# A change to a kernel

A Trainium2 kernel in Tile for eight cores. Each change is traced through the code before it is run; then its result is given, and at the end why.

## The inputs

From the reference program:

~~~python
D_MODEL = 2048
BATCH = 1
SEQ = 512
DEPTH = 1
HG_HEADS = 8
HG_HEAD_DIM = 128
HG_WIDTH = HG_HEADS * HG_HEAD_DIM
ML_HEADS = 4
ML_QK_DIM = 128
ML_V_DIM = 256
ML_QK_WIDTH = ML_HEADS * ML_QK_DIM
ML_V_WIDTH = ML_HEADS * ML_V_DIM
ML_CONV = 4
CHUNK = 64
D_FF = 5632
FFN_CONV = 3
EPS = 1e-6
SPLIT_SIZES = (HG_WIDTH, HG_WIDTH, HG_WIDTH, HG_WIDTH, 2 * ML_QK_WIDTH, ML_V_WIDTH, ML_V_WIDTH, ML_HEADS, ML_HEADS, D_MODEL, D_MODEL)
IN_WIDTH = sum(SPLIT_SIZES)
FG_OFFSET = sum(SPLIT_SIZES[:8])
kernel_name = "hybrid_hgrn2_mlstm_convffn_block"
_drawn_inputs = setup_float32
def setup_float32(seed: int = 0) -> dict:
    key = jax.random.key(0)
    ks = jax.random.split(key, 24)
    f32 = jnp.float32
    def nrm(k, shape, scale):
        return jax.random.normal(k, shape, f32) * scale
    def gains(k, shape):
        return 1.0 + nrm(k, shape, 0.05)
    b_in = nrm(ks[6], (DEPTH, IN_WIDTH), 0.02)
    b_in = b_in.at[:, FG_OFFSET:FG_OFFSET + ML_HEADS].add(jnp.linspace(3.0, 6.0, ML_HEADS, dtype=f32))
    return {
        "x": nrm(ks[0], (BATCH, SEQ, D_MODEL), 1.0),
        "norm_mix_pre": gains(ks[1], (DEPTH, D_MODEL)),
        "norm_mix_post": gains(ks[2], (DEPTH, D_MODEL)),
        "norm_ffn_pre": gains(ks[3], (DEPTH, D_MODEL)),
        "norm_ffn_post": gains(ks[4], (DEPTH, D_MODEL)),
        "w_in": nrm(ks[5], (DEPTH, D_MODEL, IN_WIDTH), D_MODEL ** -0.5),
        "b_in": b_in,
        "hg_lb_logits": nrm(ks[7], (DEPTH + 1, HG_WIDTH), 0.1),
        "hg_norm": gains(ks[8], (DEPTH, HG_WIDTH)),
        "ml_conv_w": nrm(ks[9], (DEPTH, ML_CONV, 2 * ML_QK_WIDTH), ML_CONV ** -0.5),
        "ml_conv_b": nrm(ks[10], (DEPTH, 2 * ML_QK_WIDTH), 0.02),
        "ml_norm": gains(ks[11], (DEPTH, ML_V_WIDTH)),
        "w_up_a": nrm(ks[12], (DEPTH, HG_WIDTH, D_MODEL), HG_WIDTH ** -0.5),
        "w_up_b": nrm(ks[13], (DEPTH, ML_V_WIDTH, D_MODEL), ML_V_WIDTH ** -0.5),
        "w_out": nrm(ks[14], (DEPTH, D_MODEL, D_MODEL), D_MODEL ** -0.5),
        "ffn_w_gate": nrm(ks[15], (DEPTH, D_MODEL, D_FF), D_MODEL ** -0.5),
        "ffn_w_up": nrm(ks[16], (DEPTH, D_MODEL, D_FF), D_MODEL ** -0.5),
        "ffn_conv_w": nrm(ks[17], (DEPTH, FFN_CONV, D_FF), FFN_CONV ** -0.5),
        "ffn_conv_b": nrm(ks[18], (DEPTH, D_FF), 0.02),
        "ffn_w_down": nrm(ks[19], (DEPTH, D_FF, D_MODEL), D_FF ** -0.5),
    }
def setup_float32(seed=0):
    import zlib
    import numpy as np
    out = dict(_drawn_inputs(seed))
    spreads = {}
    factors = {'hg_lb_logits': 6.629, 'ml_conv_b': 6.63, 'ffn_conv_b': 4.901}
    for name, (base, spread) in spreads.items():
        noise = np.random.default_rng([zlib.crc32(name.encode()), seed]).standard_normal(out[name].shape)
        drawn = base * np.exp(spread * noise) if base else spread * noise
        out[name] = __import__('jax').numpy.asarray(drawn.astype(out[name].dtype))
    for name, factor in factors.items():
        out[name] = (out[name] * factor).astype(out[name].dtype)
    return out
def setup_inputs():
    return {k: jnp.asarray(v).astype(jnp.bfloat16) for k, v in setup_float32(0).items()}
~~~

## The kernel

This version passes the check below. Parts that the changes do not touch are left out, as marked.

~~~python
import numpy as np
from concourse import bass, mybir
BF = mybir.dt.bfloat16
F32 = mybir.dt.float32
ALU = mybir.AluOpType
ACT = mybir.ActivationFunctionType
AX = mybir.AxisListType
ALL = ("core_a", "core_b", "hbm")
EPS = 1e-6
D = 2048
T = 512
H = 256
K1 = 1024
def input_shard_spec():
    return {
        "norm_mix_post": (None, ALL),
        "norm_ffn_pre": (None, ALL),
        "norm_ffn_post": (None, ALL),
        "hg_lb_logits": (None, ALL),
        "hg_norm": (None, ALL),
        "ml_norm": (None, ALL),
        "w_up_a": (None, None, ALL),
# ... lines 23 to 30 left out
def _tables():
    i = np.arange(128)
    le = (i[:, None] <= i[None, :])
    maskbig = np.where(le, 0.0, 1e4)
    hgmask = (le & (i[:, None] // 64 == i[None, :] // 64)).astype(np.float64)
    sel = np.zeros((8, 16))
    for r in range(8):
        sel[r, 0:8] = (np.arange(8) // 2 == r // 2)
        sel[r, 8:12] = (np.arange(4) == r // 2)
        sel[r, 12:16] = (np.arange(4) == r // 2)
    big = np.concatenate([le.astype(np.float64), maskbig, hgmask], axis=1)
    return np.eye(128, dtype=np.float32), big.astype(np.float32), sel.astype(np.float32)
def kernel(tc, ins, outs):
    nc = tc.nc
    V, S, PE, G, SP = nc.vector, nc.scalar, nc.tensor, nc.gpsimd, nc.sync
# ... lines 46 to 49 left out
    sel_d = nc.inline_tensor(sel_np, name="tab_sel")
    x_d = ins["x"][0]
    win = ins["w_in"][0].rearrange("(k p) n -> p k n", p=128)
    bin_ = ins["b_in"][0]
    GROUPS = [list(range(8))]
    with (
        tc.sbuf_pool(name="P", bufs=1) as P,
        tc.sbuf_pool(name="C", bufs=1) as C,
        tc.psum_pool(name="ps", bufs=4) as PS,
        tc.manual_schedule(),
    ):
        def at(off_k, shape, dt, name):
            return P.tile(shape, dt, name=name, offset=int(off_k * K1))
        def region(lo, hi):
            pos = [lo * K1]
            def alloc(shape, dt, name):
                n = int(np.prod(shape[1:])) * (4 if dt == F32 else 2)
                t = P.tile(shape, dt, name=name, offset=int(pos[0]))
                pos[0] += -(-n // 32) * 32
                assert pos[0] <= hi * K1, name
                return t
            return alloc
        xt = [at(4 * j, [128, D], BF, f"x{j}") for j in range(4)]
        Wiv = at(16, [128, 16, 264], BF, "Wiv")
        Wqk = at(24.5, [128, 16, 128], BF, "Wqk")
        Wf = at(28.5, [128, 16, 128], BF, "Wf")
        Wq = at(32.5, [128, 16, 128], BF, "Wq")
        Wga = at(40, [128, 16, 256], BF, "Wga")
        Wog = at(48, [128, 16, 256], BF, "Wog")
        Wgb = at(56, [128, 16, 256], BF, "Wgb")
        hT = at(64, [128, 16, T], BF, "hT")
        qkrec = at(80, [128, 8, T], BF, "qkrec")
        Wfu = at(88.5, [128, 16, 640], BF, "Wfu")
        yrec = at(111, [128, 8, 2, T], BF, "yrec")
        Wua = at(127, [128, 8, 256], BF, "Wua")
        Wub = at(131, [128, 8, 256], BF, "Wub")
        mrec = at(135, [128, 8, 2, T], BF, "mrec")
        u_a = at(160, [128, 8, 2, H], BF, "u_a")
        junk = at(152, [128, D], BF, "junk")
        xo = at(156, [128, 4, 256], BF, "xo")
        sgf = at(152, [128, T], F32, "sgf")
        kk = at(154, [128, T], F32, "kk")
        expb = at(168, [128, T], F32, "expb")
        Mbc = at(170, [128, T], F32, "Mbc")
        Dt = at(172, [128, 4, 128], F32, "Dt")
        hn = at(174, [128, 4, 128], F32, "hn")
        bcum = at(170, [128, T], F32, "bcum")
        expn = at(158, [128, T], F32, "expn")
        RX = region(0, 16)
        RU = region(176, 190.6)
        RV = region(36.5, 40)
        ident_f = C.tile([128, 128], F32, name="ident_f")
        big = C.tile([128, 384], F32, name="big")
        tri, maskbig = big[:, 0:128], big[:, 128:256]
        ident = C.tile([128, 128], BF, name="ident")
        ones_bf = C.tile([128, 128], BF, name="ones_bf")
        hgmask = C.tile([128, 128], mybir.dt.uint16, name="hgmask")
        ones_f = C.tile([128, 128], F32, name="ones_f")
        mhalf = C.tile([128, 8], F32, name="mhalf")
        epsc = C.tile([128, 1], F32, name="epsc")
        sel = C.tile([128, 16], F32, name="sel")
        prow1 = C.tile([38, 128], BF, name="prow1")
        prowf = at(172, [4, 704], BF, "prowf")
        pf = C.tile([128, 80], F32, name="pf")
        bivb = C.tile([128, 520], BF, name="bivb")
        g3b = C.tile([128, 256], BF, name="g3b")
        ld = lambda dst, src: SP.dma_start(out=dst, in_=src)
        ld(xt[0][:], x_d[0:128, :])
        ld(xt[1][:], x_d[128:256, :])
        b1 = ins["b_in"][0:1, :]
        pid = SP.partition_id()
        head = pid // 2
        qkoff = (pid // 2) * 128 + (pid % 2) * 512
        paced = []
        def big_ld(dst, src, depth=2):
            i = SP.dma_start(out=dst, in_=src)
            if len(paced) >= depth:
                tc.add_manual_dep(i.ins, paced[-depth].ins.name,
                                  mybir.DependencyInfo(mybir.DependencyClass.Sync, mybir.DependencyReason.DATA))
            paced.append(i)
        wcol = lambda dst, off, n: big_ld(dst, win[:, :, bass.ds(off, n)])
        kview = lambda n, lo, hi: ins[n][0].rearrange("(k p) n -> p k n", p=128)[:, :, lo:hi]
        S.dma_start(out=ident_f[:], in_=id_d[:, :])
        S.dma_start(out=prow1[0:16, :], in_=ins["norm_mix_pre"][0].rearrange("(k p) -> k p", p=128))
        wcol(Wga[:], pid * 256 + 7176, 256)
        ld(xt[2][:], x_d[256:384, :])
        ld(xt[3][:], x_d[384:512, :])
        bg = bin_[7176:11272].rearrange("(m r p) -> m r p", m=2, p=128)
        for m in range(2):
            ld(prow1[22 + 2 * m:24 + 2 * m, :], bg[m, bass.ds(pid * 2, 2), :])
        ld(prow1[20:21, :], b1[:, bass.ds(qkoff + 4096, 128)])
        ld(prow1[21:22, :], ins["ml_conv_b"][0:1, bass.ds(qkoff, 128)])
        ld(prow1[26:30, :], ins["ml_conv_w"][0][:, bass.ds(qkoff, 128)])
        b4 = bin_[0:4096].rearrange("(m h p) -> m h p", m=4, p=128)
        ld(prow1[16:20, :], b4[:, bass.ds(pid, 1), :].rearrange("m o p -> m (o p)"))
        wcol(Wqk[:], qkoff + 4096, 128)
        ld(prow1[30:32, :], ins["hg_lb_logits"][:, :])
        ld(prow1[32:33, :], ins["hg_norm"][:, :])
        ld(prow1[33:34, :], ins["ml_norm"][:, :])
        ld(prow1[34:36, :], ins["norm_mix_post"][0].rearrange("(b p) -> b p", p=128))
        ld(prow1[36:38, :], ins["norm_ffn_pre"][0].rearrange("(b p) -> b p", p=128))
        wcol(Wf[:], pid * 128 + 1024, 128)
        ld(xo[:], x_d.rearrange("(j p) d -> p j d", p=128)[:, :, bass.ds(pid * 256, 256)])
        ld(prowf[0:3, :], ins["ffn_conv_w"][0])
        ld(prowf[3:4, :], ins["ffn_conv_b"][0:1, :])
        ld(bivb[:, 0:128], b1[:, bass.ds(pid * 128 + 2048, 128)].broadcast_to([128, 128]))
        wcol(Wiv[:, :, 0:128], pid * 128 + 2048, 128)
        ld(bivb[:, 128:256], b1[:, bass.ds(pid * 128 + 5120, 128)].broadcast_to([128, 128]))
        ld(bivb[:, 256:264], b1[:, 7168:7176].broadcast_to([128, 8]))
        ld(Wiv[:, :, 256:264], win[:, :, 7168:7176])
        wcol(Wiv[:, :, 128:256], pid * 128 + 5120, 128)
        wcol(Wq[:], pid * 128, 128)
        ld(sel[:], sel_d[bass.ds(pid, 1), :].broadcast_to([128, 16]))
        ld(big[:], big_d[:, :])
        wcol(Wog[:, :, 0:128], pid * 128 + 6144, 128)
        ld(bivb[:, 264:392], b1[:, bass.ds(pid * 128 + 6144, 128)].broadcast_to([128, 128]))
        ld(bivb[:, 392:520], b1[:, bass.ds(pid * 128 + 3072, 128)].broadcast_to([128, 128]))
        wcol(Wog[:, :, 128:256], pid * 128 + 3072, 128)
        ld(g3b[:], ins["norm_ffn_post"][0:1, :].broadcast_to([128, 256]))
        V.memset(ones_bf[:], 1.0)
        V.memset(ones_f[:], 1.0)
        V.memset(mhalf[:], -0.5)
        V.memset(epsc[:], EPS)
        V.tensor_copy(ident[:], ident_f[:])
        def rsq(dst, src, n, scale):
            V.tensor_scalar(dst, src, scale, EPS, ALU.mult, ALU.add)
            G.tensor_tensor(out=dst, in0=dst, in1=mhalf[:, 0:n], op=ALU.pow)
        nsem = [0]
        def send(cc, dst, src):
            sem = cc.sems[nsem[0]]
            nsem[0] += 1
            inc = cc.remote_dma_broadcast_einops(dst, src, remote_sem=sem, repeat="R p f -> S p R f")
            cc.wait_inc(sem, inc, acquire=[dst])
        hsl = [slice(0, H), slice(H, T)]
        ssr = [C.tile([128, 8, 2], F32, name=f"ssr{i}") for i in range(2)]
        strec = [C.tile([128, 8, 6], F32, name=f"strec{i}") for i in range(2)]
        hqb = C.tile([128, 1], F32, name="hqb")
        ssx = C.tile([128, 4], F32, name="ssx")
        sga = C.tile([128, 2, T], BF, name="sga")
        sgb = C.tile([128, 2, T], BF, name="sgb")
        xoT = C.tile([128, 2, T], BF, name="xoT")
        uu = [u_a, None]
        W1 = region(0, 16)
        def mm16(p, W, c0, n0, n1, k0=0, k1=16):
            for k in range(k0, k1):
                PE.matmul(p[:], W[:, k, c0:c0 + 128], hT[:, k, n0:n1], start=(k == 0), stop=(k == 15))
        def proj(W, c0, n0, n1, tag="mm"):
            p = PS.tile([128, n1 - n0], F32, name="pp", tag=tag)
            mm16(p, W, c0, n0, n1)
            return p
        def gate_half(W, dst, col, hh):
            for b in range(2):
                p = proj(W, b * 128, hh * H, (hh + 1) * H)
                S.activation(dst[:, b, hsl[hh]], p[:], ACT.Sigmoid, bias=pf[:, col + b:col + b + 1])
        qab = {}
        def up_part(hh, b):
            sl = hsl[hh]
            qa = PS.tile([128, H], F32, name="qa", tag="mm")
            for r in range(8):
                PE.matmul(qa[:], Wua[:, r, b * 128:(b + 1) * 128], yrec[:, r, 0, sl], start=(r == 0), stop=(r == 7))
            qb = PS.tile([128, H], F32, name="qb", tag="mm")
            for r in range(8):
                PE.matmul(qb[:], Wub[:, r, b * 128:(b + 1) * 128], yrec[:, r, 1, sl], start=(r == 0), stop=(r == 7))
            qab[hh, b] = qa, qb
        def up_merge(cc, hh, b):
            sl = hsl[hh]
            qa, qb = qab[hh, b]
            i = 2 * hh + b
            V.tensor_tensor(m1[b][:], qa[:], sga[:, b, sl], ALU.mult)
            V.tensor_tensor(m2[b][:], qb[:], sgb[:, b, sl], ALU.mult)
            V.tensor_tensor(mg[i][:], m1[b][:], m2[b][:], ALU.add)
            send(cc, mrec[:, :, b, sl], mg[i][:])
        def wout_half(cc, hh):
            sl = hsl[hh]
            for b in range(2):
                p = PS.tile([128, H], F32, name="pmo", tag="mm")
                for i in range(16):
                    bb, r = i // 8, i % 8
                    PE.matmul(p[:], Wout[:, 2 * r + bb, b * 128:(b + 1) * 128], mrec[:, r, bb, sl],
                              start=(i == 0), stop=(i == 15))
                g1c = pf[:, 34 + b:35 + b]
                S.activation(sqs[b][:, 0, :], p[:], ACT.Square)
                V.tensor_scalar(mo1[:, b, sl], p[:], g1c, None, ALU.mult)
                S.activation(sqs[b][:, 2, :], p[:], ACT.Square, scale=g1c)
                V.tensor_tensor(sqs[b][:, 1, :], mo1[:, b, sl], xoT[:, b, sl], ALU.mult)
        def wout_stats(cc, hh):
            pst = PS.tile([128, 6], F32, name="pst", tag="ra", bufs=2)
            for jj in range(2):
                for s in (0, 2, 1):
                    for b in range(2):
                        PE.matmul(pst[:, jj * 3 + s:jj * 3 + s + 1], sqs[b][:, s, jj * 128:(jj + 1) * 128],
                                  ones_bf[:, 0:1], start=(b == 0), stop=(b == 1))
            V.tensor_copy(stt[hh][:], pst[:])
            send(cc, strec[hh][:], stt[hh][:])
        def stats(hh):
            h2 = slice(2 * hh, 2 * hh + 2)
            V.tensor_reduce(st6[:], strec[hh][:].rearrange("p r s -> p s r"), AX.X, ALU.add)
            s3 = st6[:].rearrange("p (j s) -> p j s", s=3)
            rsq(r1[:, h2], s3[:, :, 0], 2, 1.0 / D)
            bcast(r1, r1b, hh)
            V.tensor_tensor(t2[:], s3[:, :, 2], r1[:, h2], ALU.mult)
            V.scalar_tensor_tensor(t2[:], s3[:, :, 1], 2.0, t2[:], ALU.mult, ALU.add)
            V.tensor_tensor(t2[:], t2[:], r1[:, h2], ALU.mult)
            V.tensor_tensor(t2[:], t2[:], ssx[:, h2], ALU.add)
            rsq(r2[:, h2], t2[:], 2, 1.0 / D)
        def bcast(rc, rb, hh):
            pb = PS.tile([128, 2, 128], F32, name="pb", tag="ra", bufs=2)
            for jj in range(2):
                PE.matmul(pb[:, jj, :], rc[:, 2 * hh + jj:2 * hh + jj + 1].broadcast_to([128, 128]), ident_f[:],
                          start=True, stop=True)
            S.copy(rb[:, hsl[hh]], pb[:].rearrange("p j t -> p (j t)"))
        def make_u(cc, hh):
            sl = hsl[hh]
            rb = r1b[:, sl].rearrange("p (o t) -> p o t", o=1).broadcast_to([128, 2, H])
            V.tensor_tensor(x2T[:, :, sl], mo1[:, :, sl], rb, ALU.mult)
            V.tensor_tensor(x2T[:, :, sl], x2T[:, :, sl], xoT[:, :, sl], ALU.add)
            for b in range(2):
                V.tensor_scalar(us[hh][:, b, :], x2T[:, b, sl], pf[:, 36 + b:37 + b], None, ALU.mult)
                send(cc, uu[hh][:, :, b, :], us[hh][:, b, :])
        with tc.collective(
            replica_groups=GROUPS,
            shared_outs=[qkrec[:], yrec[:], mrec[:], ssr[0][:], ssr[1][:], u_a[:], strec[0][:]],
            sems=15,
        ) as cc:
            warm = PS.tile([128, 128], F32, name="warm", tag="ro", bufs=2)
            for _ in range(44):
                PE.matmul(warm[:], ones_bf[:], ones_bf[:], start=True, stop=True)
            ssp = C.tile([128, 8], F32, name="ssp")
            rx = C.tile([128, 4], F32, name="rx")
            diag = [C.tile([128, 128], BF, name=f"diag{j}") for j in range(4)]
            XS = 1152
            cj = lambda t, j: t[:, j:j + 1]
            def xss(j):
                S.activation(junk[:, 0:XS], xt[j][:, 0:XS], ACT.Square, accum_out=cj(ssp, 2 * j))
                V.scalar_tensor_tensor(junk[:, XS:], xt[j][:, XS:], 1.0, xt[j][:, XS:], ALU.mult, ALU.mult,
                                       accum_out=cj(ssp, 2 * j + 1))
            def xrs(j):
                V.tensor_tensor(cj(ssx, j), cj(ssp, 2 * j), cj(ssp, 2 * j + 1), ALU.add)
                rsq(cj(rx, j), cj(ssx, j), 1, 1.0 / D)
            def xdiag(j):
                V.tensor_scalar(diag[j][:], ident[:], cj(rx, j), None, ALU.mult)
            def xtr(hh, k):
                pt = PS.tile([128, H], F32, name="pt", tag=("ra", "ro")[k % 2], bufs=2)
                for jj in range(2):
                    j = 2 * hh + jj
                    PE.matmul(pt[:, jj * 128:(jj + 1) * 128], xt[j][:, k * 128:(k + 1) * 128], diag[j][:],
                              start=True, stop=True)
                dst = hT[:, k, hsl[hh]]
                if k % 2 == 0:
                    S.activation(dst, pt[:], ACT.Copy, scale=pf[:, k:k + 1])
                else:
                    V.tensor_scalar(dst, pt[:], pf[:, k:k + 1], None, ALU.mult)
            xss(0)
            xrs(0)
            pfp = PS.tile([128, 72], BF, name="pfp", tag="ro", bufs=2)
            PE.transpose(pfp[:, 0:16], prow1[0:16, :], ident[0:16, 0:16])
            xss(1)
            xdiag(0)
            xrs(1)
            V.tensor_copy(pf[:, 0:16], pfp[:, 0:16])
            xdiag(1)
            pga = [PS.tile([128, H], F32, name="pga", tag="mm") for _ in range(2)]
            for k in range(19):
                if k < 16:
                    xtr(0, k)
                if k in (5, 9):
                    xss(2 if k == 5 else 3)
                if k in (7, 11):
                    xrs(2 if k == 7 else 3)
                if k in (10, 14):
                    xdiag(2 if k == 10 else 3)
                if k >= 3:
                    for b in range(2):
                        mm16(pga[b], Wga, b * 128, 0, H, k - 3, k - 2)
            pqk = PS.tile([128, T], F32, name="pqk", tag="mm")
            for k in range(17):
                if k < 16:
                    xtr(1, k)
                if k >= 1:
                    PE.matmul(pqk[:, 0:H], Wqk[:, k - 1, :], hT[:, k - 1, 0:H], start=(k == 1), stop=(k == 16))
            pfp2 = PS.tile([128, 72], BF, name="pfp2", tag="ro", bufs=2)
            PE.transpose(pfp2[:, 0:38], prow1[:], ident[0:38, 0:38])
            V.tensor_copy(pf[:, 16:38], pfp2[:, 16:38])
            for b in range(2):
                S.activation(sga[:, b, 0:H], pga[b][:], ACT.Sigmoid, bias=pf[:, 22 + b:23 + b])
            V.tensor_tensor(pf[:, 38:40], pf[:, 34:36], pf[:, 36:38], ALU.mult)
            V.tensor_scalar(hqb[:], pf[:, 16:17], 0.5, None, ALU.mult)
            uq = RX([128, 3 + T], BF, "uq")
            acq = RX([128, T], F32, "acq")
            sgc = RX([128, T], BF, "sgc")
            qk1 = RX([128, T], BF, "qk1")
            qkT = RX([128, 2, T], BF, "qkT")
            G.memset(uq[:, 0:3], 0.0)
            reset = RU([128, T], BF, "reset")
            at_sb = RU([128, 4, 128], BF, "at_sb")
            kz = RU([128, 4, 2, 128], BF, "kz")
            iv = RU([128, 4, 257], BF, "iv")
            qz = RX([128, 4, 2, 128], BF, "qz")
            G.memset(reset[:], 1.0)
            G.memset(reset[:].rearrange("p (n c) -> p n c", c=64)[:, :, 0:1], 0.0)
            G.memset(iv[:, :, 256:257], 1.0)
            G.memset(at_sb[:], 0.0)
            G.memset(kz[:], 0.0)
            G.memset(qz[:], 0.0)
            p = pqk
            for k in range(16):
                PE.matmul(pqk[:, H:], Wqk[:, k, :], hT[:, k, H:], start=(k == 0), stop=(k == 15))
            S.activation(uq[:, 3:], p[:], ACT.Identity, bias=pf[:, 20:21])
            V.tensor_scalar(acq[:], uq[:, 3:], pf[:, 29:30], pf[:, 21:22], ALU.mult, ALU.add)
            for j in range(3):
                V.scalar_tensor_tensor(acq[:], uq[:, j:j + T], pf[:, 26 + j:27 + j], acq[:], ALU.mult, ALU.add)
            S.activation(sgc[:], acq[:], ACT.Sigmoid)
            V.tensor_tensor(qk1[:], acq[:], sgc[:], ALU.mult)
            send(cc, qkrec[:], qk1[:])
            SP.dma_start(out=qkT[:], in_=qkrec[:, bass.ds(head * 2, 2), :])
            big_ld(Wgb[:], win[:, :, bass.ds(pid * 256 + 9224, 256)])
            big_ld(Wua[:], kview("w_up_a", 0, 256))
            big_ld(Wub[:], kview("w_up_b", 0, 256))
            qT, kT = qkT[:, 0, :], qkT[:, 1, :]
            lbc = C.tile([128, 3], F32, name="lbc")
            dl = C.tile([128, 1], F32, name="dl")
            V.tensor_tensor(dl[:], pf[:, 30:31], pf[:, 31:32], ALU.subtract)
            S.activation(lbc[:, 0:1], dl[:], ACT.Sigmoid)
            S.activation(lbc[:, 1:2], dl[:], ACT.Sigmoid, scale=-1.0)
            V.tensor_scalar(lbc[:, 2:3], lbc[:, 1:2], -1.0, None, ALU.mult)
            g8 = C.tile([128, 4, 8], F32, name="g8")
            gt = C.tile([128, 4, 2], F32, name="gt")
            thq = RX([128, T], BF, "thq")
            ki = RX([128, T], BF, "ki")
            ke = RX([128, 8, 64], BF, "ke")
            kef = ke[:].rearrange("p n c -> p (n c)")
            ebv = expb[:].rearrange("p (n c) -> p n c", c=64)
            piv = {}
            def iv_mm(j):
                piv[j] = p = PS.tile([128, 264], F32, name="piv", tag="mm")
                for k in range(16):
                    PE.matmul(p[:], hT[:, k, j * 128:(j + 1) * 128], Wiv[:, k, :], start=(k == 0), stop=(k == 15))
            def iv_evac(j):
                V.tensor_tensor(iv[:, j, 0:256], piv[j][:, 0:256], bivb[:, 0:256], ALU.add)
            def g8_evac(j):
                V.tensor_tensor(g8[:, j, :], piv[j][:, 256:264], bivb[:, 256:264], ALU.add)
# ... lines 391 to 394 left out
            V.tensor_tensor_scan(bcum[:], reset[:], sgf[:], 0.0, ALU.mult, ALU.add)
            S.activation(expn[:], bcum[:], ACT.Exp, scale=-1.0)
            S.activation(expb[:], bcum[:], ACT.Exp)
            iv_mm(0)
            pff = PS.tile([128, 24], BF, name="pff", tag="ro", bufs=2)
            for i in range(6):
                w = 128 if i < 5 else 64
                PE.transpose(pff[0:w, 4 * i:4 * i + 4], prowf[:, i * 128:i * 128 + w], ident[0:4, 0:4])
            g8_evac(0)
            iv_evac(0)
            V.tensor_copy(pf[:, 40:60], pff[:, 0:20])
            V.tensor_copy(pf[0:64, 60:64], pff[0:64, 20:24])
            iv_mm(1)
            V.tensor_tensor(ki[:], kk[:], expn[:], ALU.mult)
            V.tensor_tensor(ke[:], ki[:].rearrange("p (n c) -> p n c", c=64),
                            ebv[:, :, 63:64].broadcast_to([128, 8, 64]), ALU.mult)
            V.tensor_copy(hgmask[:], big[:, 256:384])
            g8_evac(1)
            iv_evac(1)
            g1 = C.tile([128, 4], F32, name="g1")
            lnw = C.tile([128, 1], F32, name="lnw")
            ebase = C.tile([128, 4], F32, name="ebase")
            V.memset(ebase[:], float(np.e))
            S.activation(lnw[:], ones_f[:, 0:1], ACT.Ln)
            for b in range(2):
                px = PS.tile([128, T], BF, name="px", tag="ra", bufs=2)
                for j in range(4):
                    PE.transpose(px[:, j * 128:(j + 1) * 128], xo[:, j, b * 128:(b + 1) * 128], ident[:])
                V.tensor_copy(xoT[:, b, :], px[:])
            iv_mm(2)
            g8_evac(2)
            iv_evac(2)
            pk = PS.tile([128, 4, 128], BF, name="pk", tag="ro", bufs=2)
            for i in range(4):
                PE.transpose(pk[:, i, :], kef[:, i * 128:(i + 1) * 128], ident[:])
            S.copy(kz[0:64, :, 0, :], pk[0:64])
            S.copy(kz[64:128, :, 1, :], pk[64:128])
            Wout = at(152, [128, 16, 256], BF, "Wout")
            for c in range(0, 16, 4):
                big_ld(Wout[:, c:c + 4, :], kview("w_out", 0, 256)[:, c:c + 4, :])
            for c in range(0, 16, 2):
                big_ld(Wfu[:, c:c + 2, :], kview("ffn_w_up", 0, 640)[:, c:c + 2, :])
            iv_mm(3)
            g8_evac(3)
            lf = C.tile([128, 4], F32, name="lf")
            Bc = C.tile([128, 4], F32, name="Bc")
            ac = C.tile([128, 4], F32, name="ac")
            em = C.tile([128, 4], F32, name="em")
            lnc = C.tile([128, 1], F32, name="lnc")
            V.memset(lnc[:], 0.5 * float(np.log(128.0)))
            V.tensor_tensor(g8[:], g8[:], sel[:, 8:16].rearrange("p (o h) -> p o h", o=1).broadcast_to([128, 4, 8]),
                            ALU.mult)
            V.tensor_reduce(gt[:], g8[:].rearrange("p j (g h) -> p j g h", h=4), AX.X, ALU.add)
# ... lines 448 to 452 left out
            pq = PS.tile([128, T], F32, name="pq", tag="mm")
            mm16(pq, Wq, 0, 0, T, 0, 4)
            pkv = [PS.tile([128, 4, 128], F32, name=f"pkv{i}", tag=("ro", "ra")[i], bufs=2) for i in range(2)]
            def kv_mm(n):
                PE.matmul(pkv[n // 4][:, n % 4, :], kz[:, n // 2, n % 2, :], iv[:, n // 2, 0:128], start=True, stop=True)
            Sb = RU([128, 7, 128], BF, "Sb")
            Sf = RU([128, 2, 128], F32, "Sf")
            def state(n):
                p = pkv[n // 4][:, n % 4, :]
                if n == 0:
                    V.tensor_copy(Sf[:, 1, :], p)
                else:
                    V.scalar_tensor_tensor(Sf[:, (n + 1) % 2, :], Sf[:, n % 2, :], ebv[:, n, 63:64], p,
                                           ALU.mult, ALU.add)
                G.tensor_copy(Sb[:, n, :], Sf[:, (n + 1) % 2, :])
            pog = []
            og_at = [0, 0]
            def og(n):
                for _ in range(n):
                    j, k = og_at
                    if j == 4:
                        return
                    if k == 0:
                        pog.append(PS.tile([128, 256], F32, name="pog", tag="mm"))
                    PE.matmul(pog[j][:], hT[:, k, j * 128:(j + 1) * 128], Wog[:, k, :], start=(k == 0), stop=(k == 15))
                    og_at[1] += 1
                    if og_at[1] == 16:
                        og_at[0], og_at[1] = j + 1, 0
            ogs = RU([128, 4, 256], BF, "ogs")
            th = P.tile([128, 4, 256], BF, name="th", offset=1056)
            def og_evac(j):
                V.tensor_tensor(ogs[:, j, :], pog[j][:], bivb[:, 264:520], ALU.add)
                S.activation(th[:, j, :], ogs[:, j, :], ACT.Tanh, scale=0.5)
            for n in range(7):
                kv_mm(n)
            mm16(pq, Wq, 0, 0, T, 4, 8)
            state(0)
            state(1)
            V.scalar_tensor_tensor(lf[:], fgv, 0.0, g1[:], ALU.min, ALU.subtract)
            pB = PS.tile([128, 4], F32, name="pB", tag="ro", bufs=2)
            PE.matmul(pB[:], tri, lf[:], start=True, stop=False, skip_group_check=True)
            for j in range(3):
                PE.matmul(pB[:, j + 1:4], ones_f[:], lf[:, 0:3 - j], start=False, stop=(j == 2), skip_group_check=True)
            for n in range(2, 4):
                state(n)
            V.tensor_tensor(ac[:], igv, pB[:], ALU.subtract)
            V.tensor_copy(Bc[:], pB[:])
            for n in range(4, 7):
                state(n)
            mm16(pq, Wq, 0, 0, T, 8, 12)
            pa = PS.tile([128, T], F32, name="pa", tag="ra", bufs=2)
            for j in range(4):
                PE.matmul(pa[:, j * 128:(j + 1) * 128], ac[:, j:j + 1].broadcast_to([128, 128]), ident_f[:],
                          start=True, stop=True)
            V.tensor_tensor_scan(Mbc[:], ones_f[:, 0:1].broadcast_to([128, T]), pa[:], 0.0, ALU.mult, ALU.max)
            mm16(pq, Wq, 0, 0, T, 12, 16)
            S.activation(thq[:], pq[:], ACT.Tanh, scale=0.5, bias=hqb[:])
            psT = PS.tile([128, 4, 128], F32, name="psT", tag="ro", bufs=2)
            for j in range(4):
                sl = slice(j * 128, (j + 1) * 128)
                PE.matmul(psT[:, j, :], kT[:, sl], qT[:, sl], start=True, stop=True)
            pk2 = PS.tile([128, 3, 128], BF, name="pk2", tag="ro", bufs=2)
            for j in range(3):
                PE.transpose(pk2[:, j, :], kT[:, j * 128:(j + 1) * 128], ident[:])
            ss4 = C.tile([128, 4], F32, name="ss4")
            jk = RX([128, 128], BF, "jk")
            po = {}
            def hg_out(hh):
                po[hh] = p = PS.tile([128, 2, 128], F32, name="po", tag="ra", bufs=2)
                for jj in range(2):
                    j = 2 * hh + jj
                    PE.matmul(p[:, jj, :], at_sb[:, j, :], iv[:, j, 0:128], start=True, stop=False)
                    if j:
                        PE.matmul(p[:, jj, :], qz[:, j, 0, :], Sb[:, 2 * j - 1, :], start=False, stop=False)
                    PE.matmul(p[:, jj, :], qz[:, j, 1, :], Sb[:, 2 * j, :], start=False, stop=True)
                for jj in range(2):
                    S.activation(jk[:], p[:, jj, :], ACT.Square, accum_out=ss4[:, 2 * hh + jj:2 * hh + jj + 1])
# ... lines 530 to 536 left out
            e5 = C.tile([128, 5], F32, name="e5")
            Mend = Mbc[:].rearrange("p (j t) -> p j t", t=128)[:, :, 127]
            def dts(hh):
                for j in (2 * hh, 2 * hh + 1):
                    Mj = Mbc[:, j * 128:(j + 1) * 128]
                    V.scalar_tensor_tensor(Dt[:, j, :], Mj, ac[:, j:j + 1], maskbig, ALU.subtract, ALU.max)
                S.activation(Db[:, 2 * hh:2 * hh + 2, :], Dt[:, 2 * hh:2 * hh + 2, :], ACT.Exp, scale=-1.0)
            def pms(hh):
                h2 = slice(2 * hh, 2 * hh + 2)
                V.tensor_tensor(Pm[:, h2, :], psT[:, h2, :], Db[:, h2, :], ALU.mult)
            def gbe(j):
                S.activation(gb[:, j, :], Mbc[:, 128 * j + 128:128 * j + 256], ACT.Exp, scale=-1.0,
                             bias=Mbc[:, 128 * j + 127:128 * j + 128])
# ... lines 550 to 564 left out
            pc = PS.tile([128, 3, 129], F32, name="pc", tag="mm")
            for j in range(3):
                PE.matmul(pc[:, j, :], kt2[:, j, :], iv[:, j, 128:257], start=True, stop=True)
            V.tensor_copy(Cf[:, 1, :], pc[:, 0, :])
            G.tensor_copy(Cb[:, 0, :], Cf[:, 1, :])
            pM = PS.tile([128, 4], F32, name="pM", tag="ro", bufs=2)
            for j in range(4):
                PE.matmul(pM[:, j:j + 1], Mbc[:, j * 128:(j + 1) * 128], ident_f[:, 0:1], start=True, stop=True)
            V.tensor_tensor(em[:], pM[:], Bc[:], ALU.add)
            S.activation(em[:], em[:], ACT.Exp, scale=-1.0, bias=lnc[:])
            dts(1)
            pat = PS.tile([128, 4, 128], F32, name="pat", tag="ra", bufs=2)
            for i in range(4):
                for c in range(2):
                    PE.matmul(pat[:, i, 64 * c:64 * c + 64], ki[:, i * 128:(i + 1) * 128],
                              qz[:, i, c, 64 * c:64 * c + 64], start=True, stop=True)
            gbe(1)
            gbe(2)
# ... lines 583 to 590 left out
            SQ = 0.5 * 128.0 ** -0.5
            ssl = C.tile([128, 4], F32, name="ssl")
            den = C.tile([128, 4], F32, name="den")
            rden = C.tile([128, 4], F32, name="rden")
            sst = C.tile([128, 8, 2], F32, name="sst")
            ssum = C.tile([128, 2], F32, name="ssum")
            rdb = C.tile([128, 4], F32, name="rdb")
            rda = C.tile([128, 4], F32, name="rda")
            ybt = P.tile([128, 4, 128], BF, name="ybt", offset=3104)
            yg = RX([128, 4, 128], BF, "yg")
            ya = P.tile([128, T], BF, name="ya", offset=4128)
            yb = RX([128, T], BF, "yb")
            dga = [P.tile([128, 128], BF, name=f"dga{j}", offset=int(K1 * (168 + j / 4))) for j in range(4)]
            dgb = [P.tile([128, 128], BF, name=f"dgb{j}", offset=int(K1 * (169 + j / 4))) for j in range(4)]
            def ml_out(hh):
                pn = PS.tile([128, 2, 129], F32, name="pn", tag="mm")
                h2 = slice(2 * hh, 2 * hh + 2)
                for j in (2 * hh, 2 * hh + 1):
                    jj = j - 2 * hh
                    PE.matmul(pn[:, jj, :], Pm[:, j, :], iv[:, j, 128:257], start=True, stop=(j == 0))
                    if j:
                        PE.matmul(pn[:, jj, :], qp[:, j - 1, :], Cb[:, j - 1, :], start=False, stop=True)
                V.scalar_tensor_tensor(den[:, h2], pn[:, :, 128], -1.0, em[:, h2], ALU.mult, ALU.max)
                V.tensor_tensor(den[:, h2], den[:, h2], pn[:, :, 128], ALU.max)
# ... lines 615 to 619 left out
            def hg_norm(hh):
                h2 = slice(2 * hh, 2 * hh + 2)
                rsq(rda[:, h2], ss4[:, h2], 2, SQ * SQ / 128)
                V.scalar_tensor_tensor(ogs[:, h2, 128:256], th[:, h2, 128:256], 1.0, ogs[:, h2, 128:256], ALU.add, ALU.mult)
                V.tensor_tensor(yg[:, h2, :], po[hh][:], ogs[:, h2, 128:256], ALU.mult)
                for j in (2 * hh, 2 * hh + 1):
                    V.tensor_scalar(dga[j][:], ident[:], rda[:, j:j + 1], None, ALU.mult)
            def ml_norm(hh):
                h2 = slice(2 * hh, 2 * hh + 2)
                V.scalar_tensor_tensor(ybt[:, h2, :], th[:, h2, 0:128], 1.0, hn[:, h2, :], ALU.add, ALU.mult)
                V.tensor_tensor(sst[:], ssr[hh][:], sel[:, 0:8].rearrange("p (r o) -> p r o", o=1).broadcast_to([128, 8, 2]),
                                ALU.mult)
                V.tensor_reduce(ssum[:], sst[:].rearrange("p r s -> p s r"), AX.X, ALU.add)
                rsq(rdb[:, h2], ssum[:], 2, 1.0 / 256)
                for j in (2 * hh, 2 * hh + 1):
                    V.tensor_scalar(dgb[j][:], ident[:], rdb[:, j:j + 1], None, ALU.mult)
            def y_send(hh, which):
                src, dg, dst, gain, sc = ((yg, dga, ya, 32, 0.5 * SQ), (ybt, dgb, yb, 33, 0.5))[which]
                py = PS.tile([128, H], F32, name="py", tag="ro", bufs=2)
                for jj in range(2):
                    PE.matmul(py[:, jj * 128:(jj + 1) * 128], src[:, 2 * hh + jj, :], dg[2 * hh + jj][:], start=True, stop=True)
                V.tensor_scalar(dst[:, hsl[hh]], py[:], pf[:, gain:gain + 1], sc, ALU.mult, ALU.mult)
                send(cc, yrec[:, :, which, hsl[hh]], dst[:, hsl[hh]])
            og(8)
            ml_out(0)
            og_evac(0)
            hg_out(0)
            og(4)
            ml_out(1)
            og(8)
            og_evac(1)
            hg_out(1)
            hg_norm(0)
            og(14)
            y_send(0, 0)
            ml_norm(0)
            og(100)
            og_evac(2)
            og_evac(3)
            hg_norm(1)
            pgb = [PS.tile([128, H], F32, name="pgb", tag="mm") for _ in range(2)]
            y_send(0, 1)
            mm16(pgb[0], Wgb, 0, 0, H, 0, 8)
            y_send(1, 0)
            ml_norm(1)
            mm16(pgb[0], Wgb, 0, 0, H, 8, 16)
            mm16(pgb[1], Wgb, 128, 0, H, 0, 8)
            y_send(1, 1)
            mm16(pgb[1], Wgb, 128, 0, H, 8, 16)
            for b in range(2):
                S.activation(sgb[:, b, 0:H], pgb[b][:], ACT.Sigmoid, bias=pf[:, 24 + b:25 + b])
            Wfg = at(16, [128, 16, 640], BF, "Wfg")
            Wtl = at(36, [128, 16, 128], BF, "Wtl")
            for c in range(0, 16, 2):
                big_ld(Wfg[:, c:c + 2, :], kview("ffn_w_gate", 0, 640)[:, c:c + 2, :])
            for c in range(0, 16, 8):
                big_ld(Wtl[:, c:c + 8, 0:64], kview("ffn_w_gate", 640, 704)[:, c:c + 8, :])
                big_ld(Wtl[:, c:c + 8, 64:128], kview("ffn_w_up", 640, 704)[:, c:c + 8, :])
            m1 = [W1([128, H], BF, f"m1{i}") for i in range(2)]
            m2 = [W1([128, H], BF, f"m2{i}") for i in range(2)]
            mg = [W1([128, H], BF, f"mg{i}") for i in range(4)]
            mo1 = W1([128, 2, T], BF, "mo1")
            us = [W1([128, 2, H], BF, f"us{i}") for i in range(2)]
            sqs = [W1([128, 3, H], BF, f"sqs{i}") for i in range(2)]
            x2T = W1([128, 2, T], BF, "x2T")
            x2s = W1([128, 4, 256], BF, "x2s")
            stt = [C.tile([128, 6], F32, name=f"stt{i}") for i in range(2)]
            r1 = C.tile([128, 4], F32, name="r1")
            r2 = C.tile([128, 4], F32, name="r2")
            t2 = C.tile([128, 2], F32, name="t2")
            st6 = C.tile([128, 6], F32, name="st6")
            r1b = at(15, [128, T], BF, "r1b")
            for b in range(2):
                up_part(0, b)
                up_merge(cc, 0, b)
            gate_half(Wga, sga, 22, 1)
            wout_half(cc, 0)
            pgb = [PS.tile([128, H], F32, name="pgb", tag="mm") for _ in range(2)]
            mm16(pgb[0], Wgb, 0, H, T, 0, 12)
            wout_stats(cc, 0)
            mm16(pgb[0], Wgb, 0, H, T, 12, 16)
            mm16(pgb[1], Wgb, 128, H, T)
            for b in range(2):
                S.activation(sgb[:, b, H:], pgb[b][:], ACT.Sigmoid, bias=pf[:, 24 + b:25 + b])
            stats(0)
            up_part(1, 0)
            make_u(cc, 0)
            up_merge(cc, 1, 0)
            up_part(1, 1)
            up_merge(cc, 1, 1)
        arec = at(40, [128, 8, 6, T], BF, "arec")
        uu[1] = at(168, [128, 8, 2, H], BF, "u_b")
        Wd = at(111, [128, 8, 5, 256], BF, "Wd")
        Wdt = at(131, [128, 4, 256], BF, "Wdt")
        wd = ins["ffn_w_down"][0].rearrange("(r f) e -> f r e", f=704)
        for i in range(5):
            for r in range(0, 8, 4):
                big_ld(Wd[:, r:r + 4, i, :], wd[i * 128:(i + 1) * 128, r:r + 4, :])
        for par in range(2):
            big_ld(Wdt[64 - 64 * par:128 - 64 * par, :, :],
# ... lines 720 to 729 left out
        gp = [C.tile([128, 2 + H], BF, name=f"gp{i}") for i in range(2)]
        halo = C.tile([128, 6, 2], BF, name="halo")
        def ffn_mm(W, c0, hh):
            p = PS.tile([128, H], F32, name="pf", tag="mm")
            for i in range(16):
                b, r = i // 8, i % 8
                PE.matmul(p[:], W[:, 2 * r + b, c0:c0 + 128], uu[hh][:, r, b, :], start=(i == 0), stop=(i == 15))
            return p
        def ffn_evac(cc, i, hh, pg, pu):
# ... lines 739 to 743 left out
            P_ = slice(0, 128 if i < 5 else 64)
            O_ = P_ if i < 5 else slice(64, 128)
# ... lines 746 to 757 left out
        def ffn_block(cc, i, hh):
            if i < 5:
                pg = ffn_mm(Wfg, i * 128, hh)
                pu = ffn_mm(Wfu, i * 128, hh)
            else:
                pg = pu = ffn_mm(Wtl, 0, hh)
            ffn_evac(cc, i, hh, pg, pu)
        def tails(hh):
            for m in range(4):
                S.copy(arec[0:64, 2 * m, 5, hsl[hh]], arec[64:128, 2 * m + 1, 5, hsl[hh]])
# ... lines 768 to 795 left out
        with tc.collective(replica_groups=GROUPS, shared_outs=[frec[:], x2r[:]], sems=5) as cc:
            for b in range(2):
                px = PS.tile([128, 4, 128], BF, name="px2", tag="ra", bufs=2)
                for j in range(4):
                    PE.transpose(px[:, j, :], x2T[:, b, j * 128:(j + 1) * 128], ident[:])
                V.tensor_copy(x2s[:, :, b * 128:(b + 1) * 128], px[:])
            send(cc, x2r[:].rearrange("p r j e -> p r (j e)"), x2s[:].rearrange("p j e -> p (j e)"))
            W3 = region(152, 160)
# ... lines 804 to 807 left out
            s3 = C.tile([128, 4], F32, name="s3")
            r3 = C.tile([128, 4], F32, name="r3")
            def down(j):
                sl = slice(j * 128, (j + 1) * 128)
                p = PS.tile([128, 256], F32, name="pd", tag="mm")
                for i in range(5):
                    for r in range(8):
                        PE.matmul(p[:], arec[:, r, i, sl], Wd[:, r, i, :], start=(i == 0 and r == 0), stop=False)
                for m in range(4):
                    PE.matmul(p[:], arec[:, 2 * m, 5, sl], Wdt[:, m, :], start=False, stop=(m == 3))
                V.tensor_tensor(ffs[j][:, 0:128].bitcast(BF), p[:], g3b[:], ALU.mult)
                S.activation(jk3[:], p[:], ACT.Square, accum_out=ffs[j][:, 128:129])
                send(cc, frec[:, :, j, :], ffs[j][:])
            def final(j):
                V.tensor_reduce(s3[:, j:j + 1], frec[:, :, j, 128:129].rearrange("p r o -> p o r"), AX.X, ALU.add)
                rsq(r3[:, j:j + 1], s3[:, j:j + 1], 1, 1.0 / D)
                o = ot[j % 2][:].rearrange("p (r e) -> p r e", r=8)
                ff = frec[:, :, j, 0:128].bitcast(BF)
                NS = 6
                S.activation(o[:, NS:], ff[:, NS:, :], ACT.Copy, scale=r3[:, j:j + 1])
                V.tensor_scalar(o[:, 0:NS], ff[:, 0:NS, :], r3[:, j:j + 1], None, ALU.mult)
                G.tensor_tensor(out=o[:, NS:], in0=o[:, NS:], in1=x2r[:, NS:, j, :], op=ALU.add)
                V.tensor_tensor(o[:, 0:NS], o[:, 0:NS], x2r[:, 0:NS, j, :], ALU.add)
                SP.dma_start(out=out[0, j * 128:(j + 1) * 128, 0:NS * 256], in_=ot[j % 2][:, 0:NS * 256])
                SP.dma_start(out=out[0, j * 128:(j + 1) * 128, NS * 256:], in_=ot[j % 2][:, NS * 256:])
# ... lines 833 to 841 left out
~~~

## The check

Each version is built for the chip and then run in the instruction-level simulator with its race detector on. The run must end, and the outputs must be finite and agree with the reference within bounds. A version can fail by a data race, a semaphore race, a deadlock, NaN or inf, wrong values, a read of memory that it has not written, or a refusal by the build. The simulator fills memory that was never written with NaN and refuses most reads of bytes that still belong to an earlier tile. Tile gives a tile its slot at its first write; tiles of one tag take their slots in the order in which the code first writes them, while other ready work may be reordered; a deadlock over slots is found when the kernel is built.

## Change 1, to the kernel above

~~~diff
--- before.py
+++ after.py
@@ -86,7 +86,7 @@
         mrec = at(135, [128, 8, 2, T], BF, "mrec")
         u_a = at(160, [128, 8, 2, H], BF, "u_a")
         junk = at(152, [128, D], BF, "junk")
-        xo = at(156, [128, 4, 256], BF, "xo")
+        xo = at(160, [128, 4, 256], BF, "xo")
         sgf = at(152, [128, T], F32, "sgf")
         kk = at(154, [128, T], F32, "kk")
         expb = at(168, [128, T], F32, "expb")
@@ -149,7 +149,6 @@
         ld(prow1[34:36, :], ins["norm_mix_post"][0].rearrange("(b p) -> b p", p=128))
         ld(prow1[36:38, :], ins["norm_ffn_pre"][0].rearrange("(b p) -> b p", p=128))
         wcol(Wf[:], pid * 128 + 1024, 128)
-        ld(xo[:], x_d.rearrange("(j p) d -> p j d", p=128)[:, :, bass.ds(pid * 256, 256)])
         ld(prowf[0:3, :], ins["ffn_conv_w"][0])
         ld(prowf[3:4, :], ins["ffn_conv_b"][0:1, :])
         ld(bivb[:, 0:128], b1[:, bass.ds(pid * 128 + 2048, 128)].broadcast_to([128, 128]))
@@ -165,6 +164,7 @@
         ld(bivb[:, 264:392], b1[:, bass.ds(pid * 128 + 6144, 128)].broadcast_to([128, 128]))
         ld(bivb[:, 392:520], b1[:, bass.ds(pid * 128 + 3072, 128)].broadcast_to([128, 128]))
         wcol(Wog[:, :, 128:256], pid * 128 + 3072, 128)
+        ld(xo[:], x_d.rearrange("(j p) d -> p j d", p=128)[:, :, bass.ds(pid * 256, 256)])
         ld(g3b[:], ins["norm_ffn_post"][0:1, :].broadcast_to([128, 256]))
         V.memset(ones_bf[:], 1.0)
         V.memset(ones_f[:], 1.0)
@@ -197,8 +197,8 @@
             p = PS.tile([128, n1 - n0], F32, name="pp", tag=tag)
             mm16(p, W, c0, n0, n1)
             return p
-        def gate_half(W, dst, col, hh):
-            for b in range(2):
+        def gate_half(W, dst, col, hh, blocks):
+            for b in blocks:
                 p = proj(W, b * 128, hh * H, (hh + 1) * H)
                 S.activation(dst[:, b, hsl[hh]], p[:], ACT.Sigmoid, bias=pf[:, col + b:col + b + 1])
         qab = {}
@@ -272,8 +272,10 @@
             sems=15,
         ) as cc:
             warm = PS.tile([128, 128], F32, name="warm", tag="ro", bufs=2)
-            for _ in range(44):
-                PE.matmul(warm[:], ones_bf[:], ones_bf[:], start=True, stop=True)
+            def keep_warm(n):
+                for _ in range(n):
+                    PE.matmul(warm[:], ones_bf[:], ones_bf[:], start=True, stop=True)
+            keep_warm(44)
             ssp = C.tile([128, 8], F32, name="ssp")
             rx = C.tile([128, 4], F32, name="rx")
             diag = [C.tile([128, 128], BF, name=f"diag{j}") for j in range(4)]
@@ -292,6 +294,8 @@
                 pt = PS.tile([128, H], F32, name="pt", tag=("ra", "ro")[k % 2], bufs=2)
                 for jj in range(2):
                     j = 2 * hh + jj
+                    if j == 1 and k == 0:
+                        keep_warm(22)
                     PE.matmul(pt[:, jj * 128:(jj + 1) * 128], xt[j][:, k * 128:(k + 1) * 128], diag[j][:],
                               start=True, stop=True)
                 dst = hT[:, k, hsl[hh]]
@@ -303,24 +307,25 @@
             xrs(0)
             pfp = PS.tile([128, 72], BF, name="pfp", tag="ro", bufs=2)
             PE.transpose(pfp[:, 0:16], prow1[0:16, :], ident[0:16, 0:16])
+            keep_warm(22)
             xss(1)
             xdiag(0)
             xrs(1)
             V.tensor_copy(pf[:, 0:16], pfp[:, 0:16])
             xdiag(1)
             pga = [PS.tile([128, H], F32, name="pga", tag="mm") for _ in range(2)]
-            for k in range(19):
+            for k in range(20):
                 if k < 16:
                     xtr(0, k)
-                if k in (5, 9):
-                    xss(2 if k == 5 else 3)
-                if k in (7, 11):
-                    xrs(2 if k == 7 else 3)
-                if k in (10, 14):
+                if k in (6, 11):
+                    xss(2 if k == 6 else 3)
+                if k in (8, 13):
+                    xrs(2 if k == 8 else 3)
+                if k in (10, 15):
                     xdiag(2 if k == 10 else 3)
-                if k >= 3:
+                if k >= 4:
                     for b in range(2):
-                        mm16(pga[b], Wga, b * 128, 0, H, k - 3, k - 2)
+                        mm16(pga[b], Wga, b * 128, 0, H, k - 4, k - 3)
             pqk = PS.tile([128, T], F32, name="pqk", tag="mm")
             for k in range(17):
                 if k < 16:
@@ -355,6 +360,7 @@
             for k in range(16):
                 PE.matmul(pqk[:, H:], Wqk[:, k, :], hT[:, k, H:], start=(k == 0), stop=(k == 15))
             S.activation(uq[:, 3:], p[:], ACT.Identity, bias=pf[:, 20:21])
+            gate_half(Wga, sga, 22, 1, (0,))
             V.tensor_scalar(acq[:], uq[:, 3:], pf[:, 29:30], pf[:, 21:22], ALU.mult, ALU.add)
             for j in range(3):
                 V.scalar_tensor_tensor(acq[:], uq[:, j:j + T], pf[:, 26 + j:27 + j], acq[:], ALU.mult, ALU.add)
@@ -416,11 +422,6 @@
             ebase = C.tile([128, 4], F32, name="ebase")
             V.memset(ebase[:], float(np.e))
             S.activation(lnw[:], ones_f[:, 0:1], ACT.Ln)
-            for b in range(2):
-                px = PS.tile([128, T], BF, name="px", tag="ra", bufs=2)
-                for j in range(4):
-                    PE.transpose(px[:, j * 128:(j + 1) * 128], xo[:, j, b * 128:(b + 1) * 128], ident[:])
-                V.tensor_copy(xoT[:, b, :], px[:])
             iv_mm(2)
             g8_evac(2)
             iv_evac(2)
@@ -659,13 +660,16 @@
             hg_norm(1)
             pgb = [PS.tile([128, H], F32, name="pgb", tag="mm") for _ in range(2)]
             y_send(0, 1)
-            mm16(pgb[0], Wgb, 0, 0, H, 0, 8)
+            mm16(pgb[0], Wgb, 0, 0, H)
             y_send(1, 0)
             ml_norm(1)
-            mm16(pgb[0], Wgb, 0, 0, H, 8, 16)
-            mm16(pgb[1], Wgb, 128, 0, H, 0, 8)
+            mm16(pgb[1], Wgb, 128, 0, H)
+            for b in range(2):
+                px = PS.tile([128, T], BF, name="px", tag="ra", bufs=2)
+                for j in range(4):
+                    PE.transpose(px[:, j * 128:(j + 1) * 128], xo[:, j, b * 128:(b + 1) * 128], ident[:])
+                V.tensor_copy(xoT[:, b, :], px[:])
             y_send(1, 1)
-            mm16(pgb[1], Wgb, 128, 0, H, 8, 16)
             for b in range(2):
                 S.activation(sgb[:, b, 0:H], pgb[b][:], ACT.Sigmoid, bias=pf[:, 24 + b:25 + b])
             Wfg = at(16, [128, 16, 640], BF, "Wfg")
@@ -692,7 +696,7 @@
             for b in range(2):
                 up_part(0, b)
                 up_merge(cc, 0, b)
-            gate_half(Wga, sga, 22, 1)
+            gate_half(Wga, sga, 22, 1, (1,))
             wout_half(cc, 0)
             pgb = [PS.tile([128, H], F32, name="pgb", tag="mm") for _ in range(2)]
             mm16(pgb[0], Wgb, 0, H, T, 0, 12)
~~~

### Trace

1. Hunks in order.
 - `xo` moves from 156 to 160 KiB; shape unchanged.
 - The `ld(xo[:], ...)` moves down the SP queue, to after the last `Wog` load.
 - `gate_half` gains `blocks`.
 - `keep_warm(n)` writes `warm` (tag "ro"): 44 times, then 22 after the `pfp` transpose, then 22 inside `xtr(0, 0)`.
 - The first k loop grows to 20 trips, `pga` lags by 4, and `xss`, `xrs` and `xdiag` are re-timed.
 - `gate_half(Wga, sga, 22, 1, (0,))` is added after the `uq` evacuation (one "mm" tile).
 - The two `px` blocks (tag "ra", reading `xo`, writing `xoT`) move from before `iv_mm(2)` to before `y_send(1, 1)`.
 - The `pgb` matmuls are regrouped.
 - The late `gate_half` does block 1 only.

2. Does `warm` hold its "ro" slot too long? `warm` takes one of two slots and `pfp` the other. The first k loop's next "ro" tile is `pt` at k=1, which needs the slot of `warm` or that of `pfp`. The last `keep_warm(22)` is in `xtr(0, 0)` at jj=1, ahead of k=1 on PE. `pfp` is read by `V.tensor_copy(pf[:, 0:16], ...)`, queued on V before `xdiag(1)`. For its data that copy waits only on the transpose, already issued. `keep_warm` falls between the two matmuls of the k=0 `pt`, which use tag "ra", so the banks differ. No cycle arises.

3. Does the re-timed loop read in order?
 - k=0..3: only `xtr(0, k)`.
 - k=4: `mm16(..., 0, 1)`, start true, reading `hT[:, 0, 0:H]` written by the S evacuation at k=0.
 - k=10: after `xtr(0, 10)`, the matmuls use index 6 and `xdiag(2)` follows `xss(2)` at 6 and `xrs(2)` at 8.
 - k=15: `xdiag(3)` follows `xss(3)` at 11 and `xrs(3)` at 13.
 - k=19: index 15, stop true.
 That makes 16 indices per `pga`. The first reader of `diag[2]` and `diag[3]` is `xtr(1, 0)`, later on PE.

4. The early `gate_half`. It reads `hT[:, k, H:]`, complete after `xtr(1, 15)`, and bias `pf[:, 22:23]`, written by the `pfp2` copy above it. "mm" has four slots: `pga` 0 and 1, `pqk` 2, this `pp` 3. The evacuations by S precede the later "mm" tiles in program order, so each slot comes free. It writes `sga[:, 0, H:]` and the late call writes `sga[:, 1, H:]`. `up_merge(1, b)` reads both later. Lines 391 to 394 are left out and are not guessed at.

5. The moved `px` blocks and tag "ra". Before them come `po[0]` and `po[1]`, last read by `V.tensor_tensor(yg..., po[hh][:], ...)` in `hg_norm(0)` and `hg_norm(1)`. Both are issued on V before the `px` copies, so two slots come free. `px` is [128, 512] BF, 1024 bytes, within one bank, with a BF transpose from BF. The first `xoT` reader is `wout_half(cc, 0)` on V, later than the copies. `pgb[0]` and `pgb[1]` still each get k=0..15.

6. Why did `xo` have to move? `Wout` is [128,16,256] BF, 8192 bytes, at 152 to 160 KiB. Its `big_ld` is issued before the new place of `px`, so 156 to 158 would be overwritten. At 160 `xo` occupies 160 to 162 (4*256*2 = 2048 bytes). That clears `Wout`, and also `expn` (158 to 160) and `expb` (168).

7. Who else owns 160 to 162? `u_a = at(160, [128, 8, 2, H], BF, "u_a")` has 8*2*256*2 = 8192 bytes: 160 to 168. Before the change no printed tile overlapped it. Now `xo` is its first 2 KiB. `u_a[:]` stands in `shared_outs` of the first `tc.collective`. The `xo` load is traced before that entry; the transposes reading `xo` come deep inside it.

8. Could a peer's data physically land on `xo` too early? `make_u` sends `u_a` after `stats(0)`, which reads `strec[0]` from all eight cores. Each core sends its `strec[0]` from `wout_stats`, whose PE matmuls follow `px` in the PE stream. The Trainium skill's tensor-engine page says matmuls start and complete in program order, and PE transposes are matmuls. So a peer's `u_a` data follows this core's `xo` reads. As pure data flow, no overwrite and no race.

9. Does the handover of the buffer respect that? Peers write into `u_a` with no local write instruction. A local mark after entry is `cc.wait_inc(sem, inc, acquire=[dst])`, which follows the arrival. The address must therefore be given to the peers earlier. A collective has ready signals that its peers wait for, and they stand for the whole `shared_outs` list. The Trainium skill does not say how these are ordered against an overlapping tile.

10. Tracing that handover: for `u_a` to take bytes 160 to 162, `xo` must be released, and a release depends on all its accessors, the eight `px` transposes included. The ready signal would thus wait for `px` on PE. `px` sits in PE order behind `psT`, whose operands `kT` and `qT` come from `qkT`, loaded from `qkrec`. `qkrec` is filled by the peers' `send(cc, qkrec[:], qk1[:])`. Those sends wait for this core's ready signal, and the peers' own ready signals are held the same way. The cycle is: ready, `xo` release, `px`, `psT`, `qkrec`, peers' send, ready. It needs no particular timing.

11. Does the rest of the layout speak to this? `u_b` at 168 overlaps `expb`, `Mbc`, `Dt` and `hn`, all used inside the first collective. It is left out of this `shared_outs` and is created after the block closes. `qkrec`, `yrec`, `mrec` and `u_a` overlap nothing printed that is live in it. That matches a rule that a shared output must be free at entry, though it does not prove it. If ownership passed only at the acquire in `make_u`, step 8 would order everything and nothing would fail.

12. The moved `xo` load: SP issues it behind paced loads whose waits are on earlier DMAs only. `px` then reads written data. Closed.

13. Weighing: steps 2 to 6 and 12 close. The one standing fault is the overlap of live `xo` with shared output `u_a`, where handover at entry waits on reads that need the peers. A stop from that cycle is the leading forecast. The competing reading is a late handover, under which the version passes. An actual data overwrite is ruled out by step 8.

Verdict before the run: it deadlocks (chance of passing: 39 in 100).

### Result

The version deadlocked.

~~~text
concourse.bass_interp.DeadlockException: Deadlock detected!
Tile u_a_123 (needed by I-202, InstRemoteDMABroadcastHostgenTriggerAnt from kernel.py::269) is waiting for a slot of tag 'offset=163840 bytes=8192 bufs=1 align_bytes=32' of pool 'P' (bufs=1); live tiles on the bytes of that tag's free slots: xo_125.
If tiles on the same bytes must be live at the same time, give one of them other bytes, for example with offset= or a larger ring window.
Core 0, ins I-203, InstRegisterAlu from kernel.py::269 deadlocked waiting for instruction I-202, InstRemoteDMABroadcastHostgenTriggerAnt from kernel.py::269 to start in instruction I-203
Core 0, ins I-259, InstTensorTensor from kernel.py::176 deadlocked waiting for instruction I-203, InstRegisterAlu from kernel.py::269 to start in instruction I-259
Core 0, ins I-286, InstTensorScalarPtr from kernel.py::292 deadlocked waiting for instruction I-259, InstTensorTensor from kernel.py::176 to complete in instruction I-286
Core 0, ins I-287, InstTensorTensor from kernel.py::289 deadlocked waiting for instruction I-286, InstTensorScalarPtr from kernel.py::292 to start in instruction I-287
Core 0, ins I-288, InstTensorScalarPtr from kernel.py::175 deadlocked waiting for instruction I-287, InstTensorTensor from kernel.py::289 to complete in instruction I-288
Core 0, ins I-289, InstTensorTensor from kernel.py::176 deadlocked waiting for instruction I-288, InstTensorScalarPtr from kernel.py::175 to complete in instruction I-289
Core 0, ins I-289, InstTensorTensor from kernel.py::176 deadlocked waiting for instruction I-259, InstTensorTensor from kernel.py::176 to start in instruction I-289
Core 0, ins I-290, InstTensorCopy from kernel.py::314 deadlocked waiting for instruction I-288, InstTensorScalarPtr from kernel.py::175 to start in instruction I-290
Core 0, ins I-291, InstTensorScalarPtr from kernel.py::292 deadlocked waiting for instruction I-289, InstTensorTensor from kernel.py::176 to complete in instruction I-291
[cut]
~~~

## Trying a fix

Step 10 found this: the tile `u_a` (offset 163840, 8192 bytes) waits on live `xo`. The cycle closes locally too: I-202 holds I-203, then I-259 (`rsq`), then `xdiag` I-286, ahead of `px`. `xo` needs bytes that it does not share with `u_a`; 108.5 to 110.5 KiB lie between `Wfu` and `yrec`.

~~~diff
--- before.py
+++ after.py
@@ -87,5 +87,5 @@
         u_a = at(160, [128, 8, 2, H], BF, "u_a")
         junk = at(152, [128, D], BF, "junk")
-        xo = at(160, [128, 4, 256], BF, "xo")
+        xo = at(108.5, [128, 4, 256], BF, "xo")
         sgf = at(152, [128, T], F32, "sgf")
         kk = at(154, [128, T], F32, "kk")
~~~

`Wfu` takes 16*640*2 bytes, 20 KiB from 88.5, so it ends at 108.5; `xo` adds 2 KiB and `yrec` starts at 111. No printed tile or shared output shares those bytes, so the entry no longer waits for `px`. A left-out tile may use the gap, and the moved `px` blocks or the early `gate_half` could show a hidden fault. Their slots and readers recount cleanly, so a pass is likely. Chance of passing: 90 in 100.

The patched version passed the check.

The run confirms that `xo` at 108.5 removes the build's deadlock and that the moved `px` blocks and the early `gate_half` pass with it; the patched version was not run on a chip. The patch cures the fault for the check, adds no ordering and keeps every other hunk. It spends 2 KiB of the printed gap before `yrec`.

## Why change 1 failed

The rule that decides the case comes from the message: a shared output needs its bytes when the collective is entered, at `with tc.collective(`, and not at its first remote write. The load of `xo` is traced before that entry and so holds the bytes first.

Before the change, `xo` at 156 to 158 KiB lay clear of `u_a` and of the other buffers in `shared_outs`, so the entry waited for none of its reads.

On a chip. The build stops while the instructions are being ordered, so no program exists and nothing reaches a chip.

The trace in hindsight. Steps 7 and 10 decided it: the overlap, and an entry that waits for `px` to release `xo`. Two statements do not hold as written, and a third names another cycle than the message does. Step 6, "so 156 to 158 would be overwritten": of overlapping tiles placed by offset, the later one waits for the last use of the earlier one, so the load of `Wout` would have waited for `px`. Step 10, "The cycle is: ready, `xo` release, `px`, `psT`, `qkrec`, peers' send, ready": this is not the cycle that the message reports. The part that is printed shows a shorter chain on core 0: the entry holds the Pool queue, and with it the `rsq` that `xdiag` needs, and no peer appears in it. Step 11, "`u_a` overlap nothing printed that is live in it": with `xo` at 160 its first 2 KiB does, as step 7 says. Step 9's handover at entry was inferred, and step 13 kept a late one open; the result settles it for entry, and the patched version, which differs only in the offset of `xo`, agrees.

To carry over. When a tile that is written before a collective shares bytes with a buffer listed in its `shared_outs`, check that the last use of the tile depends on nothing that waits for the entry; a first remote write that comes late does not help, because the bytes are claimed at entry.
